# Rework of weight splitting, buffer counts and operand sums in the projection streams, with some elementwise work moved to ScalarE

A Trainium2 kernel in Tile, reviewed for correctness before it was run.

## The reference

~~~python
import math
import jax, jax.numpy as jnp
from jax import lax
import numpy as np
D_MODEL = 2048
BATCH = 1
SEQ = 256
DEPTH = 2
BLOCK_Q = 128
RMS_EPS = 1e-6
ROPE_THETA = 10000.0
MASK_VALUE = -1e30
DA_HEADS = 8
DA_QK_DIM = 128
DA_V_DIM = 2 * DA_QK_DIM
DA_WIDTH = DA_HEADS * DA_V_DIM
LAMBDA_STD = 0.1
SB_HEADS = 16
SB_HEAD_DIM = 128
SB_WIDTH = SB_HEADS * SB_HEAD_DIM
SEGMENT_SIZES = (
    2 * DA_HEADS * DA_QK_DIM,
    2 * DA_HEADS * DA_QK_DIM,
    DA_WIDTH,
    DA_WIDTH,
    SB_WIDTH,
    SB_WIDTH,
    SB_WIDTH,
    SB_WIDTH,
    D_MODEL,
    D_MODEL,
)
IN_COLS = sum(SEGMENT_SIZES)
kernel_name = "hybrid_diffattn_stickbreaking_gated"
def rms_norm(x, gain):
    xf = x.astype(jnp.float32)
    y = xf * lax.rsqrt(jnp.mean(xf * xf, axis=-1, keepdims=True) + RMS_EPS)
    return (y * gain.astype(jnp.float32)).astype(x.dtype)
def rope(x):
    s_len, d = x.shape[1], x.shape[-1]
    inv_freq = jnp.exp(-(jnp.arange(0, d, 2, dtype=jnp.float32) / d) * math.log(ROPE_THETA))
    ang = jnp.arange(s_len, dtype=jnp.float32)[:, None] * inv_freq[None, :]
    cos = jnp.cos(ang)[None, :, None, :]
    sin = jnp.sin(ang)[None, :, None, :]
    xf = x.astype(jnp.float32)
    x1, x2 = xf[..., : d // 2], xf[..., d // 2:]
    return jnp.concatenate([x1 * cos - x2 * sin, x2 * cos + x1 * sin], axis=-1).astype(x.dtype)
def to_query_blocks(t):
    b, s, h, d = t.shape
    return t.reshape(b, s // BLOCK_Q, BLOCK_Q, h, d).transpose(1, 0, 3, 2, 4)
def from_query_blocks(o):
    nb, b, h, bq, dv = o.shape
    return o.transpose(1, 0, 3, 2, 4).reshape(b, nb * bq, h * dv)
def differential_attention(q1, q2, k1, k2, v, lam):
    s_len = q1.shape[1]
    k1t = k1.transpose(0, 2, 1, 3)
    k2t = k2.transpose(0, 2, 1, 3)
    vt = v.transpose(0, 2, 1, 3)
    kpos = jnp.arange(s_len, dtype=jnp.int32)
    qpos = kpos.reshape(s_len // BLOCK_Q, BLOCK_Q)
    def block(args):
        qb1, qb2, qp = args
        causal = kpos[None, :] <= qp[:, None]
        def probs(qb, kt):
            s = jnp.einsum('bhqd,bhkd->bhqk', qb, kt, preferred_element_type=jnp.float32)
            return jax.nn.softmax(jnp.where(causal, s, MASK_VALUE), axis=-1)
        a = probs(qb1, k1t) - lam * probs(qb2, k2t)
        return jnp.einsum('bhqk,bhkd->bhqd', a.astype(vt.dtype), vt)
    out = lax.map(block, (to_query_blocks(q1), to_query_blocks(q2), qpos))
    return from_query_blocks(out)
def stick_breaking_attention(q, k, v):
    s_len = q.shape[1]
    kt = k.transpose(0, 2, 1, 3)
    vt = v.transpose(0, 2, 1, 3)
    kpos = jnp.arange(s_len, dtype=jnp.int32)
    qpos = kpos.reshape(s_len // BLOCK_Q, BLOCK_Q)
    def block(args):
        qb, qp = args
        strict = kpos[None, :] < qp[:, None]
        z = jnp.einsum('bhqd,bhkd->bhqk', qb, kt, preferred_element_type=jnp.float32)
        log_fail = jnp.where(strict, jax.nn.log_sigmoid(-z), 0.0)
        after = lax.cumsum(log_fail, axis=3, reverse=True) - log_fail
        w = jnp.where(strict, jnp.exp(jax.nn.log_sigmoid(z) + after), 0.0)
        return jnp.einsum('bhqk,bhkd->bhqd', w.astype(vt.dtype), vt)
    out = lax.map(block, (to_query_blocks(q), qpos))
    return from_query_blocks(out)
def split_columns(proj):
    parts, start = [], 0
    for size in SEGMENT_SIZES:
        parts.append(proj[..., start:start + size])
        start += size
    return parts
def hybrid_layer(x, layer_idx, norm_gain, w_in, qk_q_gain, qk_k_gain,
                 lambda_q1, lambda_k1, lambda_q2, lambda_k2, subln_gain,
                 w_branch_a, w_branch_b, w_out):
    b, s, _ = x.shape
    h = rms_norm(x, norm_gain)
    proj = jnp.einsum('bsd,de->bse', h, w_in)
    (da_q, da_k, da_v, da_z, sb_q, sb_k, sb_v, sb_z,
     gate_a, gate_b) = split_columns(proj)
    lambda_init = 0.8 - 0.6 * math.exp(-0.3 * layer_idx)
    q = rope(rms_norm(da_q.reshape(b, s, 2 * DA_HEADS, DA_QK_DIM), qk_q_gain))
    k = rope(rms_norm(da_k.reshape(b, s, 2 * DA_HEADS, DA_QK_DIM), qk_k_gain))
    q = (q * (DA_QK_DIM ** -0.5)).reshape(b, s, DA_HEADS, 2, DA_QK_DIM)
    k = k.reshape(b, s, DA_HEADS, 2, DA_QK_DIM)
    lam = (jnp.exp(jnp.sum(lambda_q1.astype(jnp.float32) * lambda_k1.astype(jnp.float32)))
           - jnp.exp(jnp.sum(lambda_q2.astype(jnp.float32) * lambda_k2.astype(jnp.float32)))
           + lambda_init)
    va = da_v.reshape(b, s, DA_HEADS, DA_V_DIM)
    oa = differential_attention(q[:, :, :, 0, :], q[:, :, :, 1, :],
                                k[:, :, :, 0, :], k[:, :, :, 1, :], va, lam)
    oa = rms_norm(oa.reshape(b, s, DA_HEADS, DA_V_DIM), subln_gain) * (1.0 - lambda_init)
    ua = oa.reshape(b, s, DA_WIDTH) * jax.nn.silu(da_z)
    qs = sb_q.reshape(b, s, SB_HEADS, SB_HEAD_DIM) * (SB_HEAD_DIM ** -0.5)
    ks = sb_k.reshape(b, s, SB_HEADS, SB_HEAD_DIM)
    vs = sb_v.reshape(b, s, SB_HEADS, SB_HEAD_DIM)
    ub = stick_breaking_attention(qs, ks, vs) * jax.nn.silu(sb_z)
    y = (jax.nn.sigmoid(gate_a) * jnp.einsum('bse,ed->bsd', ua, w_branch_a)
         + jax.nn.sigmoid(gate_b) * jnp.einsum('bse,ed->bsd', ub, w_branch_b))
    return x + jnp.einsum('bsd,de->bse', y, w_out)
def setup_inputs(seed: int = 0) -> dict:
    key = jax.random.key(seed)
    ks = jax.random.split(key, 13)
    f32 = jnp.float32
    x = jax.random.normal(ks[0], (BATCH, SEQ, D_MODEL), f32)
    norm_gain = 1.0 + 0.02 * jax.random.normal(ks[1], (DEPTH, D_MODEL), f32)
    w_in = jax.random.normal(ks[2], (DEPTH, D_MODEL, IN_COLS), f32) * D_MODEL ** -0.5
    qk_q_gain = 1.0 + 0.02 * jax.random.normal(ks[3], (DEPTH, DA_QK_DIM), f32)
    qk_k_gain = 1.0 + 0.02 * jax.random.normal(ks[4], (DEPTH, DA_QK_DIM), f32)
    lambda_q1 = LAMBDA_STD * jax.random.normal(ks[5], (DEPTH, DA_QK_DIM), f32)
    lambda_k1 = LAMBDA_STD * jax.random.normal(ks[6], (DEPTH, DA_QK_DIM), f32)
    lambda_q2 = LAMBDA_STD * jax.random.normal(ks[7], (DEPTH, DA_QK_DIM), f32)
    lambda_k2 = LAMBDA_STD * jax.random.normal(ks[8], (DEPTH, DA_QK_DIM), f32)
    subln_gain = 1.0 + 0.02 * jax.random.normal(ks[9], (DEPTH, DA_V_DIM), f32)
    w_branch_a = jax.random.normal(ks[10], (DEPTH, DA_WIDTH, D_MODEL), f32) * DA_WIDTH ** -0.5
    w_branch_b = jax.random.normal(ks[11], (DEPTH, SB_WIDTH, D_MODEL), f32) * SB_WIDTH ** -0.5
    w_out = jax.random.normal(ks[12], (DEPTH, D_MODEL, D_MODEL), f32) * D_MODEL ** -0.5
    return {"x": x, "norm_gain": norm_gain, "w_in": w_in,
            "qk_q_gain": qk_q_gain, "qk_k_gain": qk_k_gain,
            "lambda_q1": lambda_q1, "lambda_k1": lambda_k1,
            "lambda_q2": lambda_q2, "lambda_k2": lambda_k2,
            "subln_gain": subln_gain, "w_branch_a": w_branch_a,
            "w_branch_b": w_branch_b, "w_out": w_out}
def reference(x, norm_gain, w_in, qk_q_gain, qk_k_gain, lambda_q1, lambda_k1,
              lambda_q2, lambda_k2, subln_gain, w_branch_a, w_branch_b, w_out):
    for l in range(DEPTH):
        x = hybrid_layer(x, l, norm_gain[l], w_in[l], qk_q_gain[l], qk_k_gain[l],
                         lambda_q1[l], lambda_k1[l], lambda_q2[l], lambda_k2[l], subln_gain[l],
                         w_branch_a[l], w_branch_b[l], w_out[l])
    return x
_drawn_inputs = setup_inputs
def setup_inputs(seed=0):
    import zlib
    import numpy as np
    out = dict(_drawn_inputs(seed))
    spreads = {}
    factors = {'norm_gain': 3.514,
     'qk_q_gain': 8.0,
     'qk_k_gain': 8.0,
     'lambda_k2': 7.793,
     'subln_gain': 8.0}
    for name, (base, spread) in spreads.items():
        noise = np.random.default_rng([zlib.crc32(name.encode()), seed]).standard_normal(out[name].shape)
        drawn = base * np.exp(spread * noise) if base else spread * noise
        out[name] = __import__('jax').numpy.asarray(drawn.astype(out[name].dtype))
    for name, factor in factors.items():
        out[name] = (out[name] * factor).astype(out[name].dtype)
    return out
~~~

## The kernel before

This version passed the check below.

~~~python
import math
from contextlib import ExitStack
import concourse.bass as bass
import concourse.tile as tile
from concourse import mybir
from concourse.masks import make_identity
from concourse._compat import with_exitstack
F32 = mybir.dt.float32
F32R = mybir.dt.float32r
AF = mybir.ActivationFunctionType
ALU = mybir.AluOpType
AX = mybir.AxisListType
PSUM = bass.MemoryType.PSUM
P = 128
S = 256
NT = S // P
D = 2048
KT = D // P
DEPTH = 2
CW = 512
NG = D // CW
KK = 2
KP = KT // KK
HD = 128
HPG = CW // HD
VD = 256
RMS_EPS = 1e-6
EXP_LN = "natural_log_exp_and_others"
MASK = -1e30
QK_SCALE = HD ** -0.5
RAW = 10
PPB = 5
GAP = 2
DA_Q, DA_K, DA_V, DA_Z, SB_Q, SB_K, SB_V, SB_Z, GATE_A, GATE_B = range(0, 40, 4)
@with_exitstack
def trunk(ctx: ExitStack, tc: tile.TileContext, x, norm_gain, w_in, qk_gain, lam_vecs,
          subln, w_a, w_b, w_o, rope_cs, out):
    nc = tc.nc
    const = ctx.enter_context(tc.tile_pool(name="const", bufs=1))
    big = ctx.enter_context(tc.tile_pool(name="big", bufs=1))
    wp = ctx.enter_context(tc.tile_pool(name="wp", bufs=3))
    att = ctx.enter_context(tc.tile_pool(name="att", bufs=1))
    work = ctx.enter_context(tc.tile_pool(name="work", bufs=6))
    small = ctx.enter_context(tc.tile_pool(name="small", bufs=4))
    dram = ctx.enter_context(tc.tile_pool(name="dram", bufs=1, space=bass.MemoryType.DRAM))
    ps_c = ctx.enter_context(tc.tile_pool(name="ps_c", bufs=2, space=PSUM))
    ps_s = ctx.enter_context(tc.tile_pool(name="ps_s", bufs=1, space=PSUM))
    ps_at = ctx.enter_context(tc.tile_pool(name="ps_at", bufs=3, space=PSUM))
    def heads(ap):
        return ap.rearrange("p (h d) -> p h d", d=HD)
    def bc(ap, n):
        return ap.unsqueeze(2).broadcast_to([ap.shape[0], ap.shape[1], n])
    def tok():
        return work.tile([P, CW], F32, name="tok")
    def split(h, l, src):
        nc.scalar.copy(h, src)
        nc.vector.tensor_tensor(out=l, in0=src, in1=h.bitcast(F32), op=ALU.subtract)
    def mm3(ps, lh, ll, rh, rl, start, stop, more=False):
        kw = dict(skip_group_check=True) if more else {}
        nc.tensor.matmul(ps, lhsT=lh, rhs=rh, start=start, stop=False, **kw)
        nc.tensor.matmul(ps, lhsT=lh, rhs=rl, start=False, stop=False, **kw)
        nc.tensor.matmul(ps, lhsT=ll, rhs=rh, start=False, stop=stop, **kw)
    def table(name):
        tc.keep_in_program_order(nc.scalar.preload_act_table_set(name))
    table(EXP_LN)
    def raw_tile():
        return wp.tile([P, KK * CW], F32, name="raw", bufs=RAW)
    def load_raw(src):
        raw = raw_tile()
        nc.sync.dma_start(out=raw, in_=src)
        return raw
    def split_raw(raw):
        h = wp.tile([P, KK * CW], F32R, name="wh")
        l = wp.tile([P, KK * CW], F32R, name="wl")
        with tc.high_priority(offset=400):
            split(h, l, raw)
        return h, l
    def c_stream(src, lhs, fin, alt=False, gap=0):
        if alt:
            ps = [ps_s.tile([P, CW], F32, name=n) for n in ("sU", "sN")]
        else:
            ps = [ps_c.tile([P, CW], F32, name="mc") for _ in range(NT)]
        for kp in range(KP):
            h, l = split_raw(load_raw(src[kp]))
            order = [(kk, t) for kk in range(KK) for t in range(NT)]
            if kp == KP - 1:
                order.sort(key=lambda o: o[1])
            for kk, t in order:
                k = kp * KK + kk
                cs, ts = slice(kk * CW, (kk + 1) * CW), slice(t * P, (t + 1) * P)
                mm3(ps[t], lhs[0][:, k, ts], lhs[1][:, k, ts], h[:, cs], l[:, cs],
                    k == 0, k == KT - 1)
            if kp < KP - 1:
                yield
        fin(ps)
        yield
        for _ in range(gap):
            yield
    def s_stream(sl, sr, xh, sm, fin, by_dma):
        hk = KP // 2
        b11, b21, b12, b22 = sl[:hk], sl[hk:], sr[:hk], sr[hk:]
        xs, zs, ws = [None] * hk, [None] * hk, [None] * hk
        def a(half, t):
            ts = slice(t * P, (t + 1) * P)
            return [xh[i][:, half * KT // 2:(half + 1) * KT // 2, ts] for i in range(2)]
        def s(j):
            return [sm[i][:, j] for i in range(2)]
        def add(dst, src, dma_src, key):
            with tc.high_priority(offset=400):
                if key in by_dma:
                    nc.gpsimd.dma_start(out=dst, in_=dma_src, accum_op=ALU.add)
                else:
                    nc.vector.tensor_tensor(out=dst, in0=dst, in1=src, op=ALU.add)
        def prod(ps, lhs, get, after=None, more=False):
            for i in range(hk):
                raw = get(i)
                h, l = split_raw(raw)
                for kk in range(KK):
                    k = i * KK + kk
                    cs = slice(kk * CW, (kk + 1) * CW)
                    mm3(ps, lhs[0][:, k], lhs[1][:, k], h[:, cs], l[:, cs],
                        k == 0 and not more, k == KT // 2 - 1, more)
                if after is not None:
                    after(i)
                if i < hk - 1:
                    yield
        def loader(store, srcs):
            def get(i):
                store[i] = load_raw(srcs[i])
                return store[i]
            return get
        def held(nm):
            return wp.tile([P, CW], F32, name="pp", bufs=PPB)
        u_ps = ps_s.tile([P, CW], F32, name="sU")
        yield from prod(u_ps, a(0, 0), loader(xs, b11), lambda i: add(xs[i], None, b12[i], "a"))
        p1 = held("p1")
        nc.scalar.copy(p1, u_ps)
        yield
        n_ps = ps_s.tile([P, CW], F32, name="sN")
        yield from prod(n_ps, s(3), loader(zs, b22))
        yield
        def after5(i):
            add(xs[i], zs[i], b22[i], "b")
            add(zs[i], None, b12[i], "c")
        q_ps = ps_s.tile([P, CW], F32, name="sQ")
        yield from prod(q_ps, s(0), lambda i: xs[i], after5)
        p5 = held("p5")
        nc.scalar.copy(p5, q_ps)
        yield
        yield from prod(u_ps, s(1), lambda i: xs[i],
                        (lambda i: add(xs[i], None, b21[i], "d")) if "d" in by_dma else None, True)
        w = held("w")
        nc.vector.tensor_tensor(out=w, in0=u_ps, in1=p5, op=ALU.subtract)
        u = held("u")
        nc.scalar.copy(u, u_ps)
        fin(1, 0, lambda dst: nc.vector.tensor_tensor(out=dst, in0=n_ps, in1=w, op=ALU.subtract))
        yield
        v_ps = ps_s.tile([P, CW], F32, name="sQ")
        yield from prod(v_ps, s(2), lambda i: zs[i])
        fin(1, 1, lambda dst: nc.vector.scalar_tensor_tensor(
            out=dst, in0=v_ps, scalar=-1.0, in1=w, op0=ALU.mult, op1=ALU.subtract))
        yield
        r_ps = ps_s.tile([P, CW], F32, name="sN")
        yield from prod(r_ps, a(1, 0), loader(ws, b21),
                        None if "d" in by_dma else (lambda i: add(xs[i], ws[i], None, "d")))
        fin(0, 0, lambda dst: nc.vector.tensor_tensor(out=dst, in0=r_ps, in1=p1, op=ALU.add))
        yield
        yield from prod(v_ps, a(1, 1), lambda i: xs[i], None, True)
        fin(0, 1, lambda dst: nc.vector.tensor_tensor(out=dst, in0=v_ps, in1=u, op=ALU.add))
        yield
    C_STEPS, S_STEPS = KP, 7 * KP // 2
    def run(*streams):
        live = [[n, 0, g] for n, g in streams]
        while live:
            s = min(live, key=lambda s: (s[1] + 0.5) / s[0])
            if next(s[2], "end") == "end":
                live.remove(s)
            s[1] += 1
    def chain(*gens):
        for g in gens:
            yield from g
    def slot(tag, name):
        return (big.tile([P, KT, S], F32R, name=name + "h", tag=tag + "h"),
                big.tile([P, KT, S], F32R, name=name + "l", tag=tag + "l"))
    def put_T(src, dst, c, t):
        tr = ps_at.tile([P, CW], F32, name="at")
        for j in range(CW // P):
            nc.tensor.transpose(out=tr[:, j * P:(j + 1) * P], in_=src[:, j * P:(j + 1) * P],
                                identity=ident)
        js, ts = slice(c * 4, c * 4 + 4), slice(t * P, (t + 1) * P)
        split(dst[0][:, js, ts], dst[1][:, js, ts], heads(tr))
    def rsqrt_mean(ss, n):
        w = ss.shape[1]
        v = small.tile([P, 4], F32, name="rv")
        nc.gpsimd.tensor_scalar(out=v[:, :w], in0=ss, scalar1=1.0 / n, scalar2=RMS_EPS,
                                op0=ALU.mult, op1=ALU.add)
        r = small.tile([P, 4], F32, name="rr")
        nc.gpsimd.tensor_tensor(out=r[:, :w], in0=v[:, :w], in1=mhalf[:, :w], op=ALU.pow)
        return r[:, :w]
    CH_TAGS = ("qTh", "qTl", "kTh", "kTl")
    def chunk_tile(c, name):
        return att.tile([P, NT, CW], F32, name=name, tag=CH_TAGS[c])
    def squares(xk, c, t, ss_part):
        nc.scalar.activation(out=tok(), in_=xk[c][:, t], func=AF.Square,
                             accum_out=ss_part[:, t, c:c + 1])
    def gains(l):
        gb = [att.tile([P, 2, CW], F32, name="gb", tag=tag) for tag in ("gz", "hold")]
        for i in range(2):
            nc.scalar.dma_start(out=gb[i].rearrange("p a d -> p (a d)"),
                                in_=norm_gain[l:l + 1, i * 2 * CW:(i + 1) * 2 * CW]
                                .broadcast_to([P, 2 * CW]))
        return gb
    def normalised(xk, gb, ss_part):
        ssx = small.tile([P, NT], F32, name="ssx", bufs=2)
        nc.vector.tensor_reduce(out=ssx, in_=ss_part, axis=AX.X, op=ALU.add)
        r = rsqrt_mean(ssx, D)
        xt = slot("A", "xT")
        for c in range(NG):
            for t in range(NT):
                xg = tok()
                nc.vector.scalar_tensor_tensor(out=xg, in0=xk[c][:, t], scalar=r[:, t:t + 1],
                                               in1=gb[c // 2][:, c % 2], op0=ALU.mult,
                                               op1=ALU.mult)
                put_T(xg, xt, c, t)
        return xt
    def left_sums(xt):
        sm = (big.tile([P, 4, KT // 2, P], F32R, name="smh", tag="Ch"),
              big.tile([P, 4, KT // 2, P], F32R, name="sml", tag="Cl"))
        xv = [xt[i].rearrange("p (a k) s -> p a k s", a=2).bitcast(F32) for i in range(2)]
        for i in range(KP // 2):
            ks = slice(i * KK, (i + 1) * KK)
            xf = raw_tile().rearrange("p (a k s) -> p a k s", a=2, k=KK)
            for a in range(2):
                nc.vector.tensor_tensor(out=xf[:, a], in0=xv[0][:, a, ks], in1=xv[1][:, a, ks],
                                        op=ALU.add)
            sf = raw_tile().rearrange("p (j k s) -> p j k s", j=4, k=KK)
            a11, a21 = xf[:, 0, :, :P], xf[:, 0, :, P:]
            a12, a22 = xf[:, 1, :, :P], xf[:, 1, :, P:]
            for j, p0, p1, op in ((0, a21, a22, ALU.subtract), (1, sf[:, 0], a11, ALU.subtract),
                                  (2, a11, a21, ALU.subtract), (3, a12, sf[:, 1], ALU.add)):
                nc.vector.tensor_tensor(out=sf[:, j], in0=p0, in1=p1, op=op)
            for j in range(4):
                split(sm[0][:, j, ks], sm[1][:, j, ks], sf[:, j])
        return sm
    ident = const.tile([P, P], F32, name="ident")
    make_identity(nc, ident)
    mhalf = const.tile([P, 4], F32, name="mhalf")
    nc.gpsimd.memset(mhalf, -0.5)
    ss_part = small.tile([P, NT, NG], F32, name="ss_part", bufs=2)
    xk = []
    for c in range(NG):
        xc = chunk_tile(c, "xk")
        for t in range(NT):
            nc.sync.dma_start(out=xc[:, t], in_=x[t * P:(t + 1) * P, c * CW:(c + 1) * CW])
        xk.append(xc)
    gb = gains(0)
    for c in range(NG):
        for t in range(NT):
            squares(xk, c, t, ss_part)
    xt = normalised(xk, gb, ss_part)
    masks = {}
    for nm, base in (("causal", 0), ("strict", -1)):
        m = const.tile([P, S], F32, name="mask_" + nm)
        nc.gpsimd.memset(m, 0.0)
        nc.gpsimd.affine_select(out=m[:, P:], in_=m[:, P:], compare_op=ALU.is_ge, fill=MASK,
                                base=base, pattern=[[-1, P]], channel_multiplier=1)
        masks[nm] = m
    cs_ = const.tile([P, 2, NT, HD], F32, name="cs_")
    nc.scalar.dma_start(out=cs_.rearrange("p a t d -> p (a t d)"), in_=rope_cs)
    x_in = x
    for l in range(DEPTH):
        lam_init = 0.8 - 0.6 * math.exp(-0.3 * l)
        rope = {}
        g4 = tok()
        nc.scalar.dma_start(out=g4, in_=qk_gain[l:l + 1, :].broadcast_to([P, CW]))
        nc.vector.tensor_scalar(out=g4[:, :2 * HD], in0=g4[:, :2 * HD], scalar1=QK_SCALE,
                                scalar2=None, op0=ALU.mult)
        g4 = heads(g4)
        for i, nm in enumerate("qk"):
            tabs = []
            for j in range(2):
                tt = const.tile([P, NT, HD], F32, name=f"t{j}_{nm}")
                nc.vector.tensor_tensor(out=tt, in0=cs_[:, j],
                                        in1=g4[:, 2 * i + j].unsqueeze(1)
                                        .broadcast_to([P, NT, HD]), op=ALU.mult)
                tabs.append(tt)
            rope[nm] = tabs
        sg = const.tile([P, VD], F32, name="sg")
        nc.scalar.dma_start(out=sg, in_=subln[l:l + 1, :].broadcast_to([P, VD]))
        nc.vector.tensor_scalar(out=sg, in0=sg, scalar1=1.0 - lam_init, scalar2=None, op0=ALU.mult)
        ll4 = tok()
        nc.scalar.dma_start(out=ll4, in_=lam_vecs[l:l + 1, :].broadcast_to([P, CW]))
        ll4 = heads(ll4)
        lp = ll4[:, 0:2]
        nc.vector.tensor_tensor(out=lp, in0=ll4[:, 0:2], in1=ll4[:, 2:4], op=ALU.mult)
        lsum = const.tile([P, 2], F32, name="lsum")
        nc.vector.tensor_reduce(out=lsum, in_=lp, axis=AX.X, op=ALU.add)
        le = const.tile([P, 2], F32, name="le")
        nc.scalar.activation(out=le, in_=lsum, func=AF.Exp)
        nlam = small.tile([P, 1], F32, name="nlam", bufs=2)
        nc.vector.tensor_tensor(out=nlam, in0=le[:, 1:2], in1=le[:, 0:1], op=ALU.subtract)
        nc.vector.tensor_scalar(out=nlam, in0=nlam, scalar1=-lam_init, scalar2=None, op0=ALU.add)
        def w_chunk(base, g):
            return [w_in[l, base + g, kp] for kp in range(KP)]
        u_dram = {b: [dram.tile([P, KT, S], F32R, name=f"u{b}{p}") for p in "hl"] for b in "ab"}
        qT, kT = {}, {}
        def da_fin(nm, g):
            def fin(ps):
                dst = (att.tile([P, HPG, S], F32R, name=nm + "Th"),
                       att.tile([P, HPG, S], F32R, name=nm + "Tl"))
                ta, tb = rope[nm]
                for t in range(NT):
                    pv = heads(ps[t])
                    ssq = small.tile([P, HPG], F32, name="ssq")
                    junk = tok()
                    for h in range(HPG):
                        nc.scalar.activation(out=junk[:, :HD], in_=pv[:, h], func=AF.Square,
                                             accum_out=ssq[:, h:h + 1])
                    r = rsqrt_mean(ssq, HD)
                    n = tok()
                    nv = heads(n)
                    nc.vector.tensor_tensor(out=nv, in0=pv, in1=bc(r, HD), op=ALU.mult)
                    a = tok()
                    av = heads(a)
                    def tab(tb_, lo, hi):
                        return tb_[:, t, lo:hi].unsqueeze(1).broadcast_to([P, HPG, hi - lo])
                    nc.vector.tensor_tensor(out=av, in0=nv, in1=tab(ta, 0, HD), op=ALU.mult)
                    b = tok()
                    bv = heads(b)
                    nc.gpsimd.tensor_tensor(out=bv[:, :, :64], in0=nv[:, :, 64:],
                                            in1=tab(tb, 0, 64), op=ALU.mult)
                    nc.gpsimd.tensor_tensor(out=bv[:, :, 64:], in0=nv[:, :, :64],
                                            in1=tab(tb, 64, HD), op=ALU.mult)
                    nc.vector.tensor_tensor(out=a, in0=a, in1=b, op=ALU.add)
                    put_T(a, dst, 0, t)
                (qT if nm == "q" else kT)[g] = dst
            return fin
        def sb_fin(nm, g):
            def fin(ps):
                dst = (att.tile([P, HPG, S], F32R, name=nm + "Th"),
                       att.tile([P, HPG, S], F32R, name=nm + "Tl"))
                for t in range(NT):
                    n = tok()
                    nc.scalar.mul(n, ps[t], QK_SCALE if nm == "q" else 1.0)
                    put_T(n, dst, 0, t)
                (qT if nm == "q" else kT)[NG + g] = dst
            return fin
        def scores(q, k, hs, t, mask):
            nk = (t + 1) * P
            sc = ps_at.tile([P, CW], F32, name="at")
            for i, h in enumerate(hs):
                ts = slice(t * P, (t + 1) * P)
                mm3(sc[:, i * nk:(i + 1) * nk], q[0][:, h, ts], q[1][:, h, ts],
                    k[0][:, h, :nk], k[1][:, h, :nk], True, True)
            w = len(hs) * nk
            sm = tok()
            mk = mask[:, S - nk:].unsqueeze(1).broadcast_to([P, len(hs), nk])
            nc.vector.tensor_tensor(out=sm[:, :w].rearrange("p (h k) -> p h k", k=nk),
                                    in0=sc[:, :w].rearrange("p (h k) -> p h k", k=nk),
                                    in1=mk, op=ALU.add)
            return sm, nk
        def attn_pair():
            return (att.tile([P, HPG, 3, P], F32R, name="aTh"),
                    att.tile([P, HPG, 3, P], F32R, name="aTl"))
        def u_stage():
            return (att.tile([P, HPG, S], F32R, name="uh", tag="aTh"),
                    att.tile([P, HPG, S], F32R, name="ul", tag="aTl"))
        def spill(b, g, u):
            for i in range(2):
                nc.gpsimd.dma_start(out=u_dram[b][i][:, g * 4:(g + 1) * 4], in_=u[i])
        def attn_T(a, aT, hs, t):
            tr = ps_at.tile([P, CW], F32, name="at")
            w = len(hs) * (t + 1) * P
            for j in range(0, w, P):
                nc.tensor.transpose(out=tr[:, j:j + P], in_=a[:, j:j + P], identity=ident)
            hh, bb = slice(hs[0], hs[-1] + 1), slice(t, 2 * t + 1)
            split(aT[0][:, hh, bb], aT[1][:, hh, bb],
                  tr[:, :w].rearrange("p (h b k) -> p h b k", b=t + 1, k=P))
        def da_weights(g):
            aT = attn_pair()
            for t in range(NT):
                nk = (t + 1) * P
                for hs in ([[0, 1, 2, 3]] if t == 0 else [[0, 1], [2, 3]]):
                    sm, _ = scores(qT[g], kT[g], hs, t, masks["causal"])
                    n = len(hs)
                    w = n * nk
                    smv = sm[:, :w].rearrange("p (h k) -> p h k", k=nk)
                    nmx = small.tile([P, HPG], F32, name="nmx")
                    nc.vector.tensor_reduce(out=nmx[:, :n], in_=smv, axis=AX.X, op=ALU.max,
                                            negate=True)
                    sums = small.tile([P, HPG], F32, name="sums")
                    for i in range(n):
                        nc.scalar.activation(out=smv[:, i], in_=smv[:, i], func=AF.Exp,
                                             bias=nmx[:, i:i + 1], accum_out=sums[:, i:i + 1])
                    rs = small.tile([P, HPG], F32, name="rs")
                    nc.vector.reciprocal(out=rs[:, :n], in_=sums[:, :n])
                    nrs = small.tile([P, HPG], F32, name="nrs")
                    nc.vector.tensor_scalar(out=nrs[:, :n], in0=rs[:, :n], scalar1=nlam,
                                            scalar2=None, op0=ALU.mult)
                    a = tok()
                    for i in range(0, n, 2):
                        av = a[:, (i // 2) * nk:(i // 2 + 1) * nk]
                        nc.vector.tensor_scalar(out=av, in0=smv[:, i + 1],
                                                scalar1=nrs[:, i + 1:i + 2], scalar2=None,
                                                op0=ALU.mult)
                        nc.vector.scalar_tensor_tensor(out=av, in0=smv[:, i], scalar=rs[:, i:i + 1],
                                                       in1=av, op0=ALU.mult, op1=ALU.add)
                    attn_T(a, aT, [h // 2 for h in hs[::2]], t)
            return aT
        def vz_fin(v, gz, after_z=None):
            def fin_v(t, op):
                n = tok()
                op(n)
                split(v[0][:, t], v[1][:, t], n)
            def fin_z(t, op):
                op(gz[:, t])
                if t == NT - 1:
                    gf = gz.rearrange("p t d -> p (t d)")
                    nc.scalar.activation(out=gf, in_=gf, func=AF.Silu)
                    if after_z is not None:
                        after_z()
            return fin_v, fin_z
        def v_tiles():
            return (att.tile([P, NT, CW], F32R, name="vh"), att.tile([P, NT, CW], F32R, name="vl"))
        def da_out(g, aT, v, gz):
            hold = att.tile([P, NT, CW], F32, name="hold")
            for t in range(NT):
                o = ps_at.tile([P, CW], F32, name="at")
                for hd in range(2):
                    vs = slice(hd * VD, (hd + 1) * VD)
                    for j in range(t + 1):
                        mm3(o[:, vs], aT[0][:, hd, t + j], aT[1][:, hd, t + j],
                            v[0][:, j, vs], v[1][:, j, vs], j == 0, j == t)
                ssq = small.tile([P, HPG], F32, name="ssq")
                junk = tok()
                for hd in range(2):
                    nc.scalar.activation(out=junk[:, :VD], in_=o[:, hd * VD:(hd + 1) * VD],
                                         func=AF.Square, accum_out=ssq[:, hd:hd + 1])
                r = rsqrt_mean(ssq[:, :2], VD)
                on = hold[:, t]
                for hd in range(2):
                    vs = slice(hd * VD, (hd + 1) * VD)
                    nc.vector.scalar_tensor_tensor(out=on[:, vs], in0=o[:, vs],
                                                   scalar=r[:, hd:hd + 1], in1=sg, op0=ALU.mult,
                                                   op1=ALU.mult)
            us = u_stage()
            for t in range(NT):
                u = tok()
                nc.vector.tensor_tensor(out=u, in0=hold[:, t], in1=gz[:, t], op=ALU.mult)
                put_T(u, us, 0, t)
            spill("a", g, us)
        def sb_weights(g):
            wT = attn_pair()
            table(EXP_LN)
            for t in range(NT):
                for hs in ([[0, 1, 2, 3]] if t == 0 else [[0, 1], [2, 3]]):
                    sm, nk = scores(qT[NG + g], kT[NG + g], hs, t, masks["strict"])
                    e = tok()
                    nc.scalar.activation(out=e, in_=sm, func=AF.Abs)
                    nc.scalar.activation(out=e, in_=e, func=AF.Exp, scale=-1.0)
                    nc.scalar.activation(out=e, in_=e, func=AF.Ln, bias=1.0)
                    rl = tok()
                    nc.vector.tensor_scalar(out=rl, in0=sm, scalar1=0.0, scalar2=None, op0=ALU.max)
                    for i in range(len(hs)):
                        lo, hi = i * nk, (i + 1) * nk
                        rv = slice(hi - 1, lo - 1 if lo else None, -1)
                        nc.vector.tensor_tensor_scan(out=e[:, rv], data0=e[:, rv], data1=rl[:, rv],
                                                     initial=0.0, op0=ALU.add, op1=ALU.add)
                    nc.vector.tensor_tensor(out=sm, in0=sm, in1=e, op=ALU.subtract)
                    nc.scalar.activation(out=sm, in_=sm, func=AF.Exp)
                    attn_T(sm, wT, hs, t)
            return wT
        def sb_out(g, wT, v, gzT):
            us = u_stage()
            for hp in range(0, HPG, 2):
                o = ps_at.tile([P, CW], F32, name="at")
                ov = o.rearrange("p (h q) -> p h q", q=S)
                for i in range(2):
                    h = hp + i
                    vs = slice(h * HD, (h + 1) * HD)
                    mm3(ov[:, i], v[0][:, 0, vs], v[1][:, 0, vs], wT[0][:, h, 0:2].rearrange(
                        "p b q -> p (b q)"), wT[1][:, h, 0:2].rearrange("p b q -> p (b q)"),
                        True, False)
                    mm3(ov[:, i, P:], v[0][:, 1, vs], v[1][:, 1, vs], wT[0][:, h, 2], wT[1][:, h, 2],
                        False, True)
                u = tok()
                uv = u.rearrange("p (h q) -> p h q", q=S)
                nc.vector.tensor_tensor(out=uv, in0=ov, in1=gzT[:, hp:hp + 2], op=ALU.mult)
                split(us[0][:, hp:hp + 2], us[1][:, hp:hp + 2], uv)
            spill("b", g, us)
        sig = {}
        SIG_TAGS = {"a": ("qTh", "vh", "kTh", "hold"), "b": ("qTl", "vl", "kTl", "aTh")}
        def sig_tile(b, c):
            return att.tile([P, NT, CW], F32, name="sig", tag=SIG_TAGS[b][c])
        def sig_fin(b, c):
            def fin(ps):
                sig[b, c] = sig_tile(b, c)
                for t in range(NT):
                    nc.scalar.activation(out=sig[b, c][:, t], in_=ps[t], func=AF.Sigmoid)
            return fin
        def sig_s_fin(c):
            def fin(col, t, op):
                b = "ab"[col]
                if t == 0:
                    sig[b, c] = sig_tile(b, c)
                op(sig[b, c][:, t])
                if t == NT - 1:
                    sf = sig[b, c].rearrange("p t d -> p (t d)")
                    nc.scalar.activation(out=sf, in_=sf, func=AF.Sigmoid)
            return fin
        def qk_streams(n, alt=False, gap=0):
            da = n < NG
            g = n % NG
            f = da_fin if da else sb_fin
            return chain(c_stream(w_chunk(DA_Q if da else SB_Q, g), xt, f("q", g), False, gap),
                         c_stream(w_chunk(DA_K if da else SB_K, g), xt, f("k", g), alt, gap))
        run((2 * C_STEPS, qk_streams(0, alt=True)))
        sm = left_sums(xt)
        for n in range(2 * NG):
            da = n < NG
            g = n % NG
            wT = da_weights(g) if da else sb_weights(g)
            v = v_tiles()
            gz = att.tile([P, NT, CW], F32, name="gz")
            gzT = []
            def z_T():
                gzT.append(att.tile([P, HPG, S], F32, name="gzT", tag="hold"))
                for t in range(NT):
                    tr = ps_at.tile([P, CW], F32, name="at")
                    for h in range(HPG):
                        nc.tensor.transpose(out=tr[:, h * P:(h + 1) * P],
                                            in_=gz[:, t, h * P:(h + 1) * P], identity=ident)
                    nc.scalar.copy(gzT[0][:, :, t * P:(t + 1) * P], heads(tr))
            fv, fz = vz_fin(v, gz, None if da else z_T)
            cols = (fz, fv) if da else (fv, fz)
            bases = (DA_Z, DA_V) if da else (SB_V, SB_Z)
            s = s_stream(w_chunk(bases[0], g), w_chunk(bases[1], g), xt, sm,
                         lambda col, t, op: cols[col](t, op), "acd")
            if n + 1 < 2 * NG:
                c = qk_streams(n + 1, gap=GAP)
            else:
                c = chain(c_stream(w_chunk(GATE_A, 0), xt, sig_fin("a", 0), False, GAP),
                          c_stream(w_chunk(GATE_B, 0), xt, sig_fin("b", 0), False, GAP))
            run((2 * (C_STEPS + GAP), c), (S_STEPS, s))
            if da:
                da_out(g, wT, v, gz)
            else:
                sb_out(g, wT, v, gzT[0])
        run((2 * (C_STEPS + GAP), chain(
                c_stream(w_chunk(GATE_A, 2), xt, sig_fin("a", 2), False, GAP),
                c_stream(w_chunk(GATE_B, 2), xt, sig_fin("b", 2), False, GAP))),
            (S_STEPS, s_stream(w_chunk(GATE_A, 1), w_chunk(GATE_B, 1), xt, sm, sig_s_fin(1), "ac")))
        def reload(b, tag):
            u = slot(tag, "u" + b)
            for c in range(NG):
                for i in range(2):
                    ks = slice(c * 4, (c + 1) * 4)
                    nc.gpsimd.dma_start(out=u[i][:, ks], in_=u_dram[b][i][:, ks])
            return u
        ua = reload("a", "C")
        run((1, c_stream(w_chunk(GATE_A, 3), xt, sig_fin("a", 3))))
        run((1, c_stream(w_chunk(GATE_B, 3), xt, sig_fin("b", 3), True)))
        ub = reload("b", "A")
        def ya_fin(c):
            def fin(ps):
                for t in range(NT):
                    sa = sig["a", c][:, t]
                    nc.vector.tensor_tensor(out=sa, in0=ps[t], in1=sa, op=ALU.mult)
            return fin
        for c in range(NG):
            run((1, c_stream([w_a[l, c, kp] for kp in range(KP)], ua, ya_fin(c), c % 2 == 1)))
        yT = slot("C", "yT")
        def y_fin(c):
            def fin(ps):
                for t in range(NT):
                    y = tok()
                    nc.vector.tensor_tensor(out=y, in0=ps[t], in1=sig["b", c][:, t], op=ALU.mult)
                    nc.vector.tensor_tensor(out=y, in0=y, in1=sig["a", c][:, t], op=ALU.add)
                    put_T(y, yT, c, t)
            return fin
        for c in range(NG):
            run((1, c_stream([w_b[l, c, kp] for kp in range(KP)], ub, y_fin(c), c % 2 == 1)))
        last = l == DEPTH - 1
        xk = [chunk_tile(c, "xk") for c in range(NG)]
        if not last:
            x_next = dram.tile([S, D], F32, name="x_next")
            ss_part = small.tile([P, NT, NG], F32, name="ss_part", bufs=2)
            gb = gains(l + 1)
        def o_fin(c):
            cs = slice(c * CW, (c + 1) * CW)
            def fin(ps):
                for t in range(NT):
                    xn = xk[c][:, t]
                    n = 2 if last and c == NG - 1 and t == NT - 1 else 1
                    for i in range(n):
                        w = slice(i * CW // n, (i + 1) * CW // n)
                        nc.vector.tensor_tensor(out=xn[:, w], in0=ps[t][:, w], in1=xn[:, w],
                                                op=ALU.add)
                        if last:
                            eng = nc.scalar if i else nc.sync
                            eng.dma_start(out=out[t * P:(t + 1) * P,
                                                  c * CW + w.start:c * CW + w.stop],
                                          in_=xn[:, w])
                    if not last:
                        nc.gpsimd.dma_start(out=x_next[t * P:(t + 1) * P, cs], in_=xn)
                        squares(xk, c, t, ss_part)
            return fin
        for c in range(NG):
            cs = slice(c * CW, (c + 1) * CW)
            nc.gpsimd.dma_start(out=xk[c], in_=x_in[:, cs].rearrange("(t p) d -> p t d", p=P))
            run((1, c_stream([w_o[l, c, kp] for kp in range(KP)], yT, o_fin(c), c % 2 == 1)))
        if not last:
            xt = normalised(xk, gb, ss_part)
            x_in = x_next
def kernel(x, norm_gain, w_in, qk_q_gain, qk_k_gain, lambda_q1, lambda_k1, lambda_q2, lambda_k2,
           subln_gain, w_branch_a, w_branch_b, w_out):
    import numpy as np
    import concourse.bacc as bacc
    from concourse.bass_utils import run_bass_kernel_spmd
    def tiled(w):
        w = np.asarray(w)
        n = w.shape[2] // CW
        w = w.reshape(DEPTH, KP, KK, P, n, CW).transpose(0, 4, 1, 3, 2, 5)
        return np.ascontiguousarray(w).reshape(DEPTH, n, KP, P, KK * CW)
    x = np.asarray(x).reshape(S, D)
    def swap(g):
        return np.concatenate([g[:, HD // 2:], g[:, :HD // 2]], axis=1)
    qg, kg = np.asarray(qk_q_gain), np.asarray(qk_k_gain)
    qk_gain = np.concatenate([qg, swap(qg), kg, swap(kg)], axis=1)
    lam_vecs = np.concatenate([np.asarray(a) for a in (lambda_q1, lambda_q2, lambda_k1, lambda_k2)],
                              axis=1)
    f = np.float32
    inv = np.exp(-(np.arange(0, HD, 2, dtype=f) / f(HD)) * f(math.log(10000.0))).astype(f)
    ang = np.arange(S, dtype=f)[:, None] * inv[None, :]
    cos, sin = np.cos(ang).astype(f), np.sin(ang).astype(f)
    rope_cs = np.stack([np.concatenate([cos, cos], axis=1), np.concatenate([-sin, sin], axis=1)])
    rope_cs = np.ascontiguousarray(
        rope_cs.reshape(2, NT, P, HD).transpose(2, 0, 1, 3)).reshape(P, 2 * NT * HD)
    ins = [("x", x), ("norm_gain", norm_gain), ("w_in", tiled(w_in)),
           ("qk_gain", qk_gain), ("lam_vecs", lam_vecs), ("subln", subln_gain),
           ("w_a", tiled(w_branch_a)), ("w_b", tiled(w_branch_b)), ("w_o", tiled(w_out)),
           ("rope_cs", rope_cs)]
    nc = bacc.Bacc("TRN2", target_bir_lowering=False, num_devices=1)
    arrays, args = {}, []
    for name, a in ins:
        a = np.ascontiguousarray(a)
        arrays[f"in_{name}"] = a
        args.append(nc.dram_tensor(f"in_{name}", a.shape, mybir.dt.from_np(a.dtype),
                                   kind="ExternalInput").ap())
    out = nc.dram_tensor("out_0", (S, D), F32, kind="ExternalOutput").ap()
    with tile.TileContext(nc, schedule_with_timeline_sim=True) as tc:
        trunk(tc, *args, out)
    r = run_bass_kernel_spmd(nc, [arrays], core_ids=[0])
    return r.results[0]["out_0"].reshape(1, S, D)
~~~

## The change

The low half of a split weight tile is now written over the raw tile whenever the raw values are no longer needed, which allows a deeper ring of high halves. In the seven-product stream all but one of the operand sums go through accumulating DMAs. The q/k normalisation multiply and the stick-breaking ReLU move to ScalarE. To pay for the deeper ring, the rope table becomes a per-layer scratch tile and the ring of held partial products loses one slot.

~~~diff
--- before.py
+++ after.py
@@ -28,9 +28,9 @@
 EXP_LN = "natural_log_exp_and_others"
 MASK = -1e30
 QK_SCALE = HD ** -0.5
 RAW = 10
-PPB = 5
+PPB = 4
 GAP = 2
 DA_Q, DA_K, DA_V, DA_Z, SB_Q, SB_K, SB_V, SB_Z, GATE_A, GATE_B = range(0, 40, 4)
 @with_exitstack
 def trunk(ctx: ExitStack, tc: tile.TileContext, x, norm_gain, w_in, qk_gain, lam_vecs,
@@ -47,10 +47,8 @@
     ps_s = ctx.enter_context(tc.tile_pool(name="ps_s", bufs=1, space=PSUM))
     ps_at = ctx.enter_context(tc.tile_pool(name="ps_at", bufs=3, space=PSUM))
     def heads(ap):
         return ap.rearrange("p (h d) -> p h d", d=HD)
-    def bc(ap, n):
-        return ap.unsqueeze(2).broadcast_to([ap.shape[0], ap.shape[1], n])
     def tok():
         return work.tile([P, CW], F32, name="tok")
     def split(h, l, src):
         nc.scalar.copy(h, src)
@@ -68,11 +66,11 @@
     def load_raw(src):
         raw = raw_tile()
         nc.sync.dma_start(out=raw, in_=src)
         return raw
-    def split_raw(raw):
-        h = wp.tile([P, KK * CW], F32R, name="wh")
-        l = wp.tile([P, KK * CW], F32R, name="wl")
+    def split_raw(raw, last=True):
+        h = wp.tile([P, KK * CW], F32R, name="wh", bufs=5)
+        l = raw.bitcast(F32R) if last else wp.tile([P, KK * CW], F32R, name="wl")
         with tc.high_priority(offset=400):
             split(h, l, raw)
         return h, l
     def c_stream(src, lhs, fin, alt=False, gap=0):
@@ -95,27 +93,27 @@
         fin(ps)
         yield
         for _ in range(gap):
             yield
-    def s_stream(sl, sr, xh, sm, fin, by_dma):
+    def s_stream(sl, sr, xh, sm, fin):
         hk = KP // 2
         b11, b21, b12, b22 = sl[:hk], sl[hk:], sr[:hk], sr[hk:]
         xs, zs, ws = [None] * hk, [None] * hk, [None] * hk
         def a(half, t):
             ts = slice(t * P, (t + 1) * P)
             return [xh[i][:, half * KT // 2:(half + 1) * KT // 2, ts] for i in range(2)]
         def s(j):
             return [sm[i][:, j] for i in range(2)]
-        def add(dst, src, dma_src, key):
+        def add_dma(dst, src):
             with tc.high_priority(offset=400):
-                if key in by_dma:
-                    nc.gpsimd.dma_start(out=dst, in_=dma_src, accum_op=ALU.add)
-                else:
-                    nc.vector.tensor_tensor(out=dst, in0=dst, in1=src, op=ALU.add)
-        def prod(ps, lhs, get, after=None, more=False):
+                nc.gpsimd.dma_start(out=dst, in_=src, accum_op=ALU.add)
+        def add(dst, src):
+            with tc.high_priority(offset=400):
+                nc.vector.tensor_tensor(out=dst, in0=dst, in1=src, op=ALU.add)
+        def prod(ps, lhs, get, after=None, more=False, last=False):
             for i in range(hk):
                 raw = get(i)
-                h, l = split_raw(raw)
+                h, l = split_raw(raw, last)
                 for kk in range(KK):
                     k = i * KK + kk
                     cs = slice(kk * CW, (kk + 1) * CW)
                     mm3(ps, lhs[0][:, k], lhs[1][:, k], h[:, cs], l[:, cs],
@@ -131,42 +129,39 @@
             return get
         def held(nm):
             return wp.tile([P, CW], F32, name="pp", bufs=PPB)
         u_ps = ps_s.tile([P, CW], F32, name="sU")
-        yield from prod(u_ps, a(0, 0), loader(xs, b11), lambda i: add(xs[i], None, b12[i], "a"))
+        yield from prod(u_ps, a(0, 0), loader(xs, b11), lambda i: add_dma(xs[i], b12[i]))
         p1 = held("p1")
         nc.scalar.copy(p1, u_ps)
         yield
         n_ps = ps_s.tile([P, CW], F32, name="sN")
-        yield from prod(n_ps, s(3), loader(zs, b22))
-        yield
-        def after5(i):
-            add(xs[i], zs[i], b22[i], "b")
-            add(zs[i], None, b12[i], "c")
+        yield from prod(n_ps, s(3), loader(zs, b22), lambda i: add_dma(zs[i], b12[i]))
+        yield
         q_ps = ps_s.tile([P, CW], F32, name="sQ")
-        yield from prod(q_ps, s(0), lambda i: xs[i], after5)
+        yield from prod(q_ps, s(0), lambda i: xs[i], lambda i: add_dma(xs[i], b22[i]))
         p5 = held("p5")
         nc.scalar.copy(p5, q_ps)
         yield
-        yield from prod(u_ps, s(1), lambda i: xs[i],
-                        (lambda i: add(xs[i], None, b21[i], "d")) if "d" in by_dma else None, True)
+        yield from prod(u_ps, s(1), lambda i: xs[i], None, True)
         w = held("w")
         nc.vector.tensor_tensor(out=w, in0=u_ps, in1=p5, op=ALU.subtract)
         u = held("u")
         nc.scalar.copy(u, u_ps)
         fin(1, 0, lambda dst: nc.vector.tensor_tensor(out=dst, in0=n_ps, in1=w, op=ALU.subtract))
         yield
         v_ps = ps_s.tile([P, CW], F32, name="sQ")
-        yield from prod(v_ps, s(2), lambda i: zs[i])
+        yield from prod(v_ps, s(2), lambda i: zs[i], None, False, True)
         fin(1, 1, lambda dst: nc.vector.scalar_tensor_tensor(
             out=dst, in0=v_ps, scalar=-1.0, in1=w, op0=ALU.mult, op1=ALU.subtract))
         yield
+        def add_w(i):
+            add(xs[i], ws[i])
         r_ps = ps_s.tile([P, CW], F32, name="sN")
-        yield from prod(r_ps, a(1, 0), loader(ws, b21),
-                        None if "d" in by_dma else (lambda i: add(xs[i], ws[i], None, "d")))
+        yield from prod(r_ps, a(1, 0), loader(ws, b21), add_w)
         fin(0, 0, lambda dst: nc.vector.tensor_tensor(out=dst, in0=r_ps, in1=p1, op=ALU.add))
         yield
-        yield from prod(v_ps, a(1, 1), lambda i: xs[i], None, True)
+        yield from prod(v_ps, a(1, 1), lambda i: xs[i], None, True, True)
         fin(0, 1, lambda dst: nc.vector.tensor_tensor(out=dst, in0=v_ps, in1=u, op=ALU.add))
         yield
     C_STEPS, S_STEPS = KP, 7 * KP // 2
     def run(*streams):
@@ -264,10 +259,8 @@
         nc.gpsimd.memset(m, 0.0)
         nc.gpsimd.affine_select(out=m[:, P:], in_=m[:, P:], compare_op=ALU.is_ge, fill=MASK,
                                 base=base, pattern=[[-1, P]], channel_multiplier=1)
         masks[nm] = m
-    cs_ = const.tile([P, 2, NT, HD], F32, name="cs_")
-    nc.scalar.dma_start(out=cs_.rearrange("p a t d -> p (a t d)"), in_=rope_cs)
     x_in = x
     for l in range(DEPTH):
         lam_init = 0.8 - 0.6 * math.exp(-0.3 * l)
         rope = {}
@@ -275,8 +268,11 @@
         nc.scalar.dma_start(out=g4, in_=qk_gain[l:l + 1, :].broadcast_to([P, CW]))
         nc.vector.tensor_scalar(out=g4[:, :2 * HD], in0=g4[:, :2 * HD], scalar1=QK_SCALE,
                                 scalar2=None, op0=ALU.mult)
         g4 = heads(g4)
+        cs_ = tok()
+        nc.scalar.dma_start(out=cs_, in_=rope_cs)
+        cs_ = cs_.rearrange("p (a t d) -> p a t d", a=2, t=NT)
         for i, nm in enumerate("qk"):
             tabs = []
             for j in range(2):
                 tt = const.tile([P, NT, HD], F32, name=f"t{j}_{nm}")
@@ -318,9 +314,10 @@
                                              accum_out=ssq[:, h:h + 1])
                     r = rsqrt_mean(ssq, HD)
                     n = tok()
                     nv = heads(n)
-                    nc.vector.tensor_tensor(out=nv, in0=pv, in1=bc(r, HD), op=ALU.mult)
+                    for h in range(HPG):
+                        nc.scalar.mul(nv[:, h], pv[:, h], r[:, h:h + 1])
                     a = tok()
                     av = heads(a)
                     def tab(tb_, lo, hi):
                         return tb_[:, t, lo:hi].unsqueeze(1).broadcast_to([P, HPG, hi - lo])
@@ -459,9 +456,9 @@
                     nc.scalar.activation(out=e, in_=sm, func=AF.Abs)
                     nc.scalar.activation(out=e, in_=e, func=AF.Exp, scale=-1.0)
                     nc.scalar.activation(out=e, in_=e, func=AF.Ln, bias=1.0)
                     rl = tok()
-                    nc.vector.tensor_scalar(out=rl, in0=sm, scalar1=0.0, scalar2=None, op0=ALU.max)
+                    nc.scalar.activation(out=rl, in_=sm, func=AF.Relu)
                     for i in range(len(hs)):
                         lo, hi = i * nk, (i + 1) * nk
                         rv = slice(hi - 1, lo - 1 if lo else None, -1)
                         nc.vector.tensor_tensor_scan(out=e[:, rv], data0=e[:, rv], data1=rl[:, rv],
@@ -534,9 +531,9 @@
             fv, fz = vz_fin(v, gz, None if da else z_T)
             cols = (fz, fv) if da else (fv, fz)
             bases = (DA_Z, DA_V) if da else (SB_V, SB_Z)
             s = s_stream(w_chunk(bases[0], g), w_chunk(bases[1], g), xt, sm,
-                         lambda col, t, op: cols[col](t, op), "acd")
+                         lambda col, t, op: cols[col](t, op))
             if n + 1 < 2 * NG:
                 c = qk_streams(n + 1, gap=GAP)
             else:
                 c = chain(c_stream(w_chunk(GATE_A, 0), xt, sig_fin("a", 0), False, GAP),
@@ -548,9 +545,9 @@
                 sb_out(g, wT, v, gzT[0])
         run((2 * (C_STEPS + GAP), chain(
                 c_stream(w_chunk(GATE_A, 2), xt, sig_fin("a", 2), False, GAP),
                 c_stream(w_chunk(GATE_B, 2), xt, sig_fin("b", 2), False, GAP))),
-            (S_STEPS, s_stream(w_chunk(GATE_A, 1), w_chunk(GATE_B, 1), xt, sm, sig_s_fin(1), "ac")))
+            (S_STEPS, s_stream(w_chunk(GATE_A, 1), w_chunk(GATE_B, 1), xt, sm, sig_s_fin(1))))
         def reload(b, tag):
             u = slot(tag, "u" + b)
             for c in range(NG):
                 for i in range(2):
~~~

## The check

The check is the build for the chip, then a run in the instruction-level simulator with its race detector on. The run must end, and the outputs must be finite and agree with the reference within bounds. The ways it can end:

A. it passes
B. a data race: two accesses to the same memory (SBUF, PSUM or DRAM) that nothing orders, a PSUM bank conflict among them
C. a semaphore race: a wait that different increments can meet, or an increment or clear that is not ordered with a wait and can change what the wait sees
D. deadlock or hang: instructions wait on each other for ever, whether the build finds the cycle, the simulator stops, or the run times out
E. NaN or inf turns up in an output or on the way
F. wrong values: finite, but they differ from the reference by more than the check allows
G. a read of memory that was never written or still holds another tile's data, or an access out of bounds
H. the build refuses the kernel: no space, an operand or instruction that the hardware rules do not allow, or a check of the builder such as low-precision accumulation
I. the chip stops the program with an error

## The review, before the run

**SBUF space (least trusted).** All pools stay open together, so their sizes add. Bytes per partition after the change, small tiles padded to 32 bytes:

- `const`: `ident` 512, `mhalf` 32, two masks 2048, four rope tables 4096, `sg` 1024, `lsum` and `le` 64. Sum 7776.
- `big`: tags Ah, Al, Ch, Cl at 16384 each. Sum 65536.
- `wp`: `raw` 10 × 4096, `wh` 5 × 4096, `wl` 3 × 4096, `pp` 4 × 2048. Sum 81920.
- `att`: `qTh/qTl/kTh/kTl` 16384, `gz` and `hold` 8192, `aTh/aTl` 12288, `vh/vl` 8192. Sum 45056.
- `work`: 6 × 2048 = 12288.
- `small`: about 1088.

The total is 213664. The "SBUF — State Buffer" page of the Trainium skill gives 224 KiB active less 16 KiB of descriptor scratch, about 208 KiB or 212992 bytes. The sum is 672 over. With no padding of the small tiles it is 213048, still 56 over.

The earlier version came to 209568 and fitted with 3424 spare. `bufs=5` on `wh` costs 8192. `PPB = 4` and the removed `cs_` constant return 4096. The net growth of 4096 exceeds the spare. `wl` keeps its three slots because non-final products still request it. Only a limit somewhat above 208 KiB would save this.

**In-place split.** `l = raw.bitcast(F32R)` is written by the subtraction that reads `raw` and `h`. The ScalarE copy precedes it through `h`, and the update is elementwise at equal addresses. Matmuls read the same tile, so its release follows them. A remaining doubt is whether a build check on float32r operands objects to a buffer that a plain F32 DMA also wrote. The last engine write is F32R.

**Which raws may be destroyed.** In `c_stream` each raw is used once. In `s_stream` only `s(2)` on `zs` and the final `a(1, 1)` on `xs` pass `last=True`. The `ws` product uses `wl`, so `add_w` reads intact B21.

**Sums.**
- `xs` goes B11, +B12, +B22, +B21, as before.
- `zs` becomes B22+B12 after product two. Its old reader, the VectorE add of `zs` into `xs`, is replaced by a DMA from `b22`.
- Each accumulating DMA is a tracked access to the same tile, with the split's reads ahead of it. The pattern was already used for `xs` and `zs`.

**Slots and deadlock.**
- Raw: four `xs`, four `zs` and one `c_stream` tile are live at worst, 9 of 10. The `ws` loads come after `zs` dies.
- `left_sums` needs two raws at a time.
- `wh` and `wl` are taken in code order, and the oldest holder can always finish.
- `pp`: `p1`, `p5`, `w`, `u` are exactly four per stream. The next stream's `p1` waits for a slot whose readers come earlier in the code.

**PSUM.** Banks are unchanged: two `mc`, three for `sU/sN/sQ`, three `at`, eight in all. The accumulation flags are untouched.

**Rope table.** `rope_cs` is [128, 512] and `tok()` is [128, 512]; the view gives a=2, t=2, d=128. `g4` and `cs_` hold two of six slots and are last read by the table multiplies.

**ScalarE moves.** `nc.scalar.mul(nv[:, h], pv[:, h], r[:, h:h + 1])` uses a per-partition scale, which the engine takes as a pointer operand. `bc` has no other user. ReLU of the masked -1e30 is 0, like the old max. The Trainium skill's "ScalarE: Activation LUTs" page puts relu in every table set. Both score shapes fill all 512 columns, so `rl` and `e` are fully written.

The dataflow holds. The space sum is the one suspicion that no line of code closes.

A 0.33, B 0.02, C 0.01, D 0.03, E 0.01, F 0.02, G 0.01, H 0.56, I 0.01

Forecast: H

## The result

The version was refused by the build.

~~~text
ValueError: Not enough space for pool "small" with 1.0625 kb per partition, max_allocated=0 in MemoryType.SB. There was 0.25 kb per partition left
  Pool allocated at kernel.py:44
  line 649, in kernel: trunk(tc, *args, out)
~~~

## The repair

A later version passed the same check. Against the failing version:

~~~diff
--- before.py
+++ after.py
@@ -29,7 +29,7 @@
 MASK = -1e30
 QK_SCALE = HD ** -0.5
 RAW = 10
-PPB = 4
+PPB = 5
 GAP = 2
 DA_Q, DA_K, DA_V, DA_Z, SB_Q, SB_K, SB_V, SB_Z, GATE_A, GATE_B = range(0, 40, 4)
 @with_exitstack
@@ -67,9 +67,9 @@
         raw = raw_tile()
         nc.sync.dma_start(out=raw, in_=src)
         return raw
-    def split_raw(raw, last=True):
-        h = wp.tile([P, KK * CW], F32R, name="wh", bufs=5)
-        l = raw.bitcast(F32R) if last else wp.tile([P, KK * CW], F32R, name="wl")
+    def split_raw(raw):
+        h = wp.tile([P, KK * CW], F32R, name="wh", bufs=4)
+        l = wp.tile([P, KK * CW], F32R, name="wl")
         with tc.high_priority(offset=400):
             split(h, l, raw)
         return h, l
@@ -109,10 +109,10 @@
         def add(dst, src):
             with tc.high_priority(offset=400):
                 nc.vector.tensor_tensor(out=dst, in0=dst, in1=src, op=ALU.add)
-        def prod(ps, lhs, get, after=None, more=False, last=False):
+        def prod(ps, lhs, get, after=None, more=False):
             for i in range(hk):
                 raw = get(i)
-                h, l = split_raw(raw, last)
+                h, l = split_raw(raw)
                 for kk in range(KK):
                     k = i * KK + kk
                     cs = slice(kk * CW, (kk + 1) * CW)
@@ -150,7 +150,7 @@
         fin(1, 0, lambda dst: nc.vector.tensor_tensor(out=dst, in0=n_ps, in1=w, op=ALU.subtract))
         yield
         v_ps = ps_s.tile([P, CW], F32, name="sQ")
-        yield from prod(v_ps, s(2), lambda i: zs[i], None, False, True)
+        yield from prod(v_ps, s(2), lambda i: zs[i], None, False)
         fin(1, 1, lambda dst: nc.vector.scalar_tensor_tensor(
             out=dst, in0=v_ps, scalar=-1.0, in1=w, op0=ALU.mult, op1=ALU.subtract))
         yield
@@ -160,7 +160,7 @@
         yield from prod(r_ps, a(1, 0), loader(ws, b21), add_w)
         fin(0, 0, lambda dst: nc.vector.tensor_tensor(out=dst, in0=r_ps, in1=p1, op=ALU.add))
         yield
-        yield from prod(v_ps, a(1, 1), lambda i: xs[i], None, True, True)
+        yield from prod(v_ps, a(1, 1), lambda i: xs[i], None, True)
         fin(0, 1, lambda dst: nc.vector.tensor_tensor(out=dst, in0=v_ps, in1=u, op=ALU.add))
         yield
     C_STEPS, S_STEPS = KP, 7 * KP // 2
~~~

## Which parts matter

Each of these was run through the same check:

- only the part of the repair at lines 32 to 32 (from `PPB = 4`) of the failing version: was refused by the build ("ValueError: Not enough space for pool "work" with 12 kb per partition, max_allocated=0 in MemoryType.SB. There was 10.25 kb per partition left /   Pool allocated at kernel.py:43 /   line 649, in kernel: trunk(tc, *args, out)")
- only the part of the repair at lines 153 to 153 (from `yield from prod(v_ps, s(2), lambda i: zs[i], None, False, True)`) of the failing version: was refused by the build, as before
- only the part of the repair at lines 163 to 163 (from `yield from prod(v_ps, a(1, 1), lambda i: xs[i], None, True, True)`) of the failing version: was refused by the build, as before
- the repair without its part at lines 32 to 32 (from `PPB = 4`) of the failing version: passed the check
- the repair without its part at lines 70 to 72 (from `def split_raw(raw, last=True):`) of the failing version: was refused by the build ("DOES NOT COMPILE: [INTERNAL_ERROR] [NCC_INLA001] Unhandled exception with message: === BIR verification failed === / Reason: Instruction output is consumed by FP32r matmult I-253 but is not rounded to FP32r / Instruction: I-248")

## Why

**The fault.** All SBUF pools stay open together, and their sizes per partition add up to more than the builder allows. The lines are `h = wp.tile([P, KK * CW], F32R, name="wh", bufs=5)` and the `wl` request that still follows it.

`wh` grows from the pool's 3 slots to 5, which is 2 × 4096 = 8192 bytes. `wl` gives nothing back. `prod` in the seven-product stream still calls `split_raw(raw, last)` with `last=False` for most products, so its three slots remain. `PPB = 4` returns 2048 bytes and moving `cs_` out of `const` returns 2048. The net growth is 4096 bytes.

**The arithmetic.** In order of opening, with small tiles padded to 32 bytes:

- `const` 7776, `big` 65536, `wp` 81920, `att` 45056, `work` 12288. Sum 212576.
- `small` is seven tags of 4 × 32 and three of 2 × 32, which is 1088 bytes. That is the message's 1.0625 kb.

The message leaves 256 bytes before `small`, so the limit is 212576 + 256 = 212832 and the build is 832 bytes short. `small` did not grow; it is named because it is the first pool, in order of opening, that no longer fits.

The run with `PPB = 5` alone confirms this. The pools before `work` then take 202336, and the reported 10.25 kb left is 10496. The sum is again 212832. The version before the change needed 209568 and had 3264 spare.

**The repair.** The part at lines 70 to 72 does the work. With `bufs=4`, and with `PPB = 5`, `wp` is 79872 and the total 211616, which leaves 1216. That cures the space fault.

The same part also removes `raw.bitcast(F32R)`, and a run shows that this matters separately. The repair without lines 70 to 72 keeps `bufs=5`, but its callers no longer pass `last`. Every split then takes the default `last=True`, `wl` is never requested, and the total is 203424. Space suffices, and the build stops later: "Instruction output is consumed by FP32r matmult I-253 but is not rounded to FP32r".

So the in-place low half is very probably a second obstacle in the failing version too, hidden behind the first. `raw` is an F32 tile written by a plain DMA and then read by matmuls through an F32R view.

**Lines that did not cause the shortage.**

- `PPB = 5` only adds 2048 bytes. Alone it makes the shortage worse, and the repair passes without it.
- The `s(2)` and `a(1, 1)` lines (153 and 163) only choose between the raw tile and a `wl` slot that is reserved anyway. Each alone was refused as before.
- The DMA sums, the rope table in `tok()`, the ScalarE normalisation and the ReLU stay in the version that passes.

**Not settled.** `bufs=4` with the bitcast kept was not run. It would need 209568 and fit. The rounding check would probably refuse it, because `c_stream` calls `split_raw` in the same form in both versions.

The message does not show which write I-248 is; the F32 load is a candidate. `bufs=3`, or `bufs=5` with `wl` cut to two slots and no bitcast, was not run. The limit lies 160 bytes under 208 KiB, and nothing shown says what takes them.

## On a chip

The program never reaches a chip, because the builder finds no room for `small`; the "SBUF — State Buffer" page of the Trainium skill puts usable space at about 208 KiB per partition, so the limit is essentially that usable space. What a chip would do with the unrounded float32r operand of the second refusal is shown nowhere.

## The review in hindsight

The review forecast H and named the cause. The deciding step was to add every open pool, tag by tag with padding, and to notice that "`wl` keeps its three slots because non-final products still request it". Its pool sums agree with both space messages to the byte: the two give the same limit. Only its limit was off: it used 212992, and the messages give 212832.

There is one real flaw. On the in-place split it wrote "A remaining doubt is whether a build check on float32r operands objects to a buffer that a plain F32 DMA also wrote. The last engine write is F32R." The second sentence treats the last writer as what counts, without a source. A run of the repair without lines 70 to 72 shows that a build check does refuse this form of `split_raw`. The code hinted at it: in the passing version every F32R matmul operand lives in a tile declared F32R, and every bitcast goes the other way, to F32.

That doubt, kept open, would have raised H further. The closing line instead calls the space sum "the one suspicion that no line of code closes", and 0.33 on a pass was too much with two separate build objections in view.

## What to carry to other kernels

When a change deepens a tile ring, add up slots times bytes for every pool open at the same time, and count a tag in full as long as any path still requests it. The pool named in the message is the first that no longer fits, which need not be the one that grew. A buffer refusal can hide a later one: here, viewing an F32 tile that a DMA fills as F32R for a matmul belonged to code that the back end refused once the space sufficed.
